# A change to a kernel

A Trainium2 kernel in raw Bass. Each change is traced through the code before it is run; then its result is given, and at the end why.

## The inputs

From the reference program:

~~~python
D_MODEL = 1024
BATCH = 1
SEQ = 512
DEPTH = 1
GLA_HEADS = 4
GLA_DK = 128
GLA_DV = 128
GLA_RANK = 16
GLA_TAU = 16.0
GLA_CHUNK = 64
CONV_CH = D_MODEL // 2
CONV_K = 3
SWA_Q_HEADS = 8
SWA_KV_HEADS = 2
SWA_HEAD_DIM = 64
SWA_WINDOW = 128
D_FF = 2816
FFN_CONV_K = 3
N_BRANCH = 3
EPS = 1e-6
MIX_SIZES = (
    GLA_HEADS * GLA_DK,
    GLA_HEADS * GLA_DK,
    GLA_HEADS * GLA_DV,
    GLA_HEADS * GLA_DV,
    GLA_RANK,
    CONV_CH,
    CONV_CH,
    CONV_CH,
    SWA_Q_HEADS * SWA_HEAD_DIM,
    SWA_KV_HEADS * SWA_HEAD_DIM,
    SWA_KV_HEADS * SWA_HEAD_DIM,
    N_BRANCH * D_MODEL,
)
D_IN_TOTAL = sum(MIX_SIZES)
DEPTH_2 = 2
ATTN_HEADS = 8
ATTN_HEAD_DIM = 64
ATTN_WIDTH = ATTN_HEADS * ATTN_HEAD_DIM
IDX_HEADS = 4
IDX_HEAD_DIM = 64
MAX_TOPK = 256
Q_BLOCK = 128
HGRN_HEADS = 4
HGRN_KEY_DIM = 128
HGRN_VAL_DIM = 128
HGRN_F_WIDTH = HGRN_HEADS * HGRN_KEY_DIM
HGRN_WIDTH = HGRN_HEADS * HGRN_VAL_DIM
HGRN_CHUNK = 64
D_FF_2 = -(-8 * D_MODEL // (3 * 256)) * 256
def setup_inputs(seed=0):
    out = dict(first_inputs(seed))
    for name, value in second_inputs(seed + 1).items():
        if name != "x":
            out[name + "_2"] = value
    return out
def setup_inputs(seed=0):
    import zlib
    import numpy as np
    out = dict(_drawn_inputs(seed))
    spreads = {}
    factors = {'gla_b_alpha': 8.0,
     'gla_norm_g': 7.172,
     'swa_sinks': 8.0,
     'g_ffn': 3.686,
     'norm_mix_2': 5.458,
     'norm_ffn_2': 4.767,
     'q_norm_2': 8.0,
     'k_norm_2': 8.0,
     'hgrn_norm_2': 8.0,
     'hgrn_lower_bound_2': 6.152}
    for name, (base, spread) in spreads.items():
        noise = np.random.default_rng([zlib.crc32(name.encode()), seed]).standard_normal(out[name].shape)
        drawn = base * np.exp(spread * noise) if base else spread * noise
        out[name] = __import__('jax').numpy.asarray(drawn.astype(out[name].dtype))
    for name, factor in factors.items():
        out[name] = (out[name] * factor).astype(out[name].dtype)
    return out
~~~

## The kernel

This version passes the check below. Parts that the changes do not touch are left out, as marked.

~~~python
from contextlib import ExitStack
import concourse.bass as bass
from concourse import mybir
import numpy as np
F32 = mybir.dt.float32
F32R = mybir.dt.float32r
I32 = mybir.dt.int32
U8 = mybir.dt.uint8
ALU = mybir.AluOpType
ACT = mybir.ActivationFunctionType
AX = mybir.AxisListType.X
P = 128
T = 512
NT = T // P
# ... lines 15 to 29 left out
HD = 64
LAYERS = 2
# ... lines 32 to 55 left out
K_ID, K_BLK, K_ROT, K_CAUS, K_DIST, K_INV = 0, 128, 256, 384, 512, 768
N_CONST = 769
N_SUM = LEVELS + 2
class Semaphores:
    def __init__(self, sem):
# ... lines 61 to 76 left out
        self.pair_full = sem("pair_full")
# ... lines 78 to 89 left out
        self.v_lo = sem("v_lo")
        self.pair_scaled = sem("pair_scaled")
        self.scale_done = sem("scale_done")
# ... lines 93 to 98 stand in the diff
        self.ln_done = sem("ln_done")
        self.lg_ready = sem("lg_ready")
        self.lg_T = sem("lg_T")
# ... lines 102 to 134 left out
        self.rope_done = sem("rope_done")
# ... lines 136 to 149 left out
        self.dve_chain = sem("dve_chain")
# ... lines 151 to 155 left out
def weight_panels(a):
    out = []
    def cols(w, c0, rows=None):
        r0, nk = rows or (0, w.shape[0] // P)
# ... lines 160 to 192 left out
    for l in range(LAYERS):
# ... lines 194 to 204 left out
CORE_UNITS = NT * H // 2
# ... lines 206 to 211 left out
SIDE_SPARSE = (2, [4] * NT)
SELECT_CORE, SELECT_POST = (8, 8), 9
HEAD_PAIRS = [(m, p) for m in range(NT) for p in range(AH // 2)]
SELECT_LATE = ((NT - 1) * TOPK // 8 - sum(SELECT_CORE) - SELECT_POST, (NT - 1) * AH // 2 - 1)
# ... lines 216 to 227 left out
def build_program(nc, a, out):
# ... lines 229 to 231 left out
    with ctx:
        def sb(name, shape, dt=F32):
            return ctx.enter_context(nc.sbuf_tensor(name, shape, dt))
# ... lines 235 to 241 left out
        tmp = [sb(f"tmp{i}", [P, 2, T]) for i in range(4)]
        const = sb("const", [P, N_CONST])
# ... lines 244 to 251 left out
        small = sb("small", [P, 64])
        cosT = sb("cosT", [P, T])
        sinT = sb("sinT", [P, T])
# ... lines 255 to 257 left out
        iw = sb("iw", [P, NT, 4])
        ident, blk, rot = const[:, K_ID:K_ID + P], const[:, K_BLK:K_BLK + P], const[:, K_ROT:K_ROT + P]
        causal = const[:, K_CAUS:K_CAUS + P]
        dist = const[:, K_DIST:K_DIST + 2 * P]
        psum = ctx.enter_context(nc.psum_tensor("psum", [P, 8, T], F32))
        pair = [psum[:, 0:2, :], psum[:, 2:4, :]]
        X = [psum[:, 4 + b, :] for b in range(4)]
        X4 = psum[:, 4:8, :]
        arena = (nc.sbuf_base + 31) // 32 * 32
        def at(name, kib, shape, dt=F32):
            return nc.alloc_sbuf_tensor_at(name, shape, dt, offset=arena + int(kib * 1024))
        wl = [nc.alloc_sbuf_tensor_at(f"wl{i}", [P, 2048], F32R, offset=ring + 8192 * i) for i in range(3)]
        brh = [at(f"brh{b}", k, [P, MC, T], F32R) for b, k in enumerate((0, 63, 16))]
        brl = [at(f"brl{b}", k + 8, [P, MC, T], F32R) for b, k in enumerate((0, 63, 16))]
# ... lines 272 to 274 left out
        gv = at("gv", 24, [P, NT, MIX])
# ... lines 276 to 291 left out
        sv = at("sv", 61, [P, NT, P])
        aq = at("aq", 49, [P, MC, T])
        ak = at("ak", 57, [P, MC, T])
        av = at("av", 65, [P, NT, MIX])
        iq = at("iq", 73, [P, 2, T])
        ik = at("ik", 77, [P, T])
        qk_pair = [aq[:, 0:2, :], aq[:, 2:4, :], ak[:, 0:2, :], ak[:, 2:4, :]]
# ... lines 299 to 306 left out
        silu1 = at("silu1", 12, [P, 2, T])
        bias2 = at("bias2", 42, [P, 3 * P])
        bias3 = at("bias3", 20, [P, 4 * P])
# ... lines 310 to 316 stand in the diff
        early = [at(f"early{i}", 24 + 4 * i, [P, 2, T]) for i in range(2)]
        late = [tmp[0], tmp[1]]
        fh = [at(f"fh{i}", 32 * i, [P, 8, T], F32R) for i in range(2)]
# ... lines 320 to 328 left out
        xtok = nc.alloc_sbuf_tensor_at("xtok", [P, NT, D], F32, offset=ul_at)
# ... lines 330 to 334 left out
        S = Semaphores(lambda name: ctx.enter_context(nc.semaphore(name)))
        x_in = [S.x_in0, S.x_in1]
        raw_in = [S.raw_in0, S.raw_in1, S.raw_in2]
# ... lines 338 to 343 stand in the diff
                self.at = {}
            def up(self, sem, by=1):
                self.at[sem.name] = self.at.get(sem.name, 0) + by
                return self.at[sem.name]
# ... lines 348 to 367 left out
        def _(pe):
            t = Turns()
            n = Place()
            mm = nc.tensor.matmul
# ... lines 372 to 375 left out
            def new_pair():
                if n.q >= 2:
                    pe.wait_ge(pair_free[n.q % 2], n.q // 2)
                n.q += 1
                return pair[(n.q - 1) % 2]
# ... lines 381 to 386 left out
            def products(dst, terms, first, last):
                todo = [xy for h, l, r, q in terms for xy in ((h, r), (h, q), (l, r))]
                for i, (x, y) in enumerate(todo):
                    ins = mm(dst, x, y, start=first and i == 0, stop=last and i == len(todo) - 1)
                return ins
            def project(xh, xl, offsets=(0, P), w=None):
                h, l = w or panel()
                dst = new_pair()
                nk = h.shape[1]
                if n.fresh:
                    for k in range(nk):
                        if n.fresh is not S.m_lo or k % 2 == 0:
                            pe.wait_ge(n.fresh, t.up(n.fresh))
                        for i, off in enumerate(offsets):
# ... lines 401 to 404 left out
                    ins.then_inc(S.pair_full, 1)
# ... lines 406 to 409 left out
                for i, off in enumerate(offsets):
                    for k0 in range(0, nk, 4):
# ... lines 412 to 414 left out
                        if i == len(offsets) - 1 and k0 + 4 >= nk:
                            ins.then_inc(S.pair_full, 1)
# ... lines 417 to 419 left out
            def project_tokens(width=256, xh=uh, xl=ul):
                h, l = panel()
                dst = new_pair()
# ... lines 423 to 425 left out
                for m in range(NT):
# ... lines 427 to 430 left out
                    if m == NT - 1:
                        ins.then_inc(S.pair_full, 1)
                        panel_end[n.p - 1] = n.q
                    yield
            def sum_squares():
                sums = 2 if n.final else 1
                pe.wait_ge(S.n_part, t.up(S.n_part, DC // 2 - 1))
                for b in range(sums):
                    mm(X[b], ones[:], sqsum[:, b, :], start=True, stop=False)
                t.up(S.n_square, DC // 2 - 1)
                for i in range(2):
                    pe.wait_ge(S.n_square, t.up(S.n_square))
                    for b in range(sums):
                        ins = mm(X[b], ones[:], tmp[1 + 2 * b][:, i, :], start=False, stop=(i == 1))
# ... lines 445 to 454 left out
            def core(side, total, logs=0):
# ... lines 456 to 469 left out
                for u in range(CORE_UNITS):
# ... lines 471 to 477 left out
                    for i in range(2):
# ... lines 479 to 482 left out
                        for b in range(3):
                            cols = slice(3 * P * b, 3 * P * (b + 1))
                            mm(X[1 + b][:, 0:3 * P], lth[:, u % 2, i, :], summask[:, cols], start=True, stop=False)
                            ins = mm(X[1 + b][:, 0:3 * P], ltl[:, u % 2, i, :], summask[:, cols], start=False, stop=True)
# ... lines 487 to 499 left out
                    for i in range(2):
                        h = 2 * hp + i
                        ins = mm(X[1][:, i * P:(i + 1) * P], gk[:, h, tok], gq[:, h, tok], start=True, stop=True)
                    for l in range(LEVELS):
                        pe.wait_ge(S.lev_ready, t.up(S.lev_ready))
                        for i in range(2):
                            ins = mm(level_scores(l)[:, i, :, :], dec[:, i, l, :], odd_blocks(dec[:, i, l, :], l),
# ... lines 507 to 531 left out
            def core_chunked(side, total):
# ... lines 533 to 541 left out
                for u in range(CORE_UNITS):
# ... lines 543 to 548 left out
                    for i in range(2):
                        mm(X[1 + i], lth[:, u % 2, i, :], csum[:], start=True, stop=False)
                        ins = mm(X[1 + i], ltl[:, u % 2, i, :], csum[:], start=False, stop=True)
# ... lines 552 to 564 left out
                    for c0, keys, queries in ((0, C_LEVEL, C_LEVEL), (2 * P, C_KEY, C_QUERY)):
                        pe.wait_ge(S.lev_ready, t.up(S.lev_ready))
                        for i in range(2):
                            ins = mm(X[3][:, c0 + i * P:c0 + (i + 1) * P], cdec[:, i, keys, :], cdec[:, i, queries, :],
# ... lines 569 to 577 left out
                    for i in range(2):
                        h = 2 * hp + i
                        ins = mm(X[0][:, i * P:(i + 1) * P], gv[:, m, h * P:(h + 1) * P], attT[:, i, :], start=True, stop=(m == 0))
                        if m > 0:
                            ins = mm(X[0][:, i * P:(i + 1) * P], state[:, h, :], cdec[:, i, C_CUM, :], start=False, stop=True)
                    ins.then_inc(S.out_done, 1)
                    for i in range(2):
                        h = 2 * hp + i
                        ins = mm(X[1][:, i * P:(i + 1) * P], kdt[:, i, :], gv[:, m, h * P:(h + 1) * P], start=True, stop=True)
# ... lines 587 to 591 left out
            def sum_heads():
                pe.wait_ge(S.g_square, t.up(S.g_square))
                for i in range(2):
                    ins = mm(X[i], ones[:], tmp[1][:, i, :], start=True, stop=True)
# ... lines 596 to 610 left out
            def attention(q, kof, vof, blocks, side, first_steps, side_steps, indexed=False):
                def qk(i):
# ... lines 613 to 616 left out
                    for e in range(2):
                        ins = mm(X[e][:, 0:(b1 - b0) * P], q[HD * e:HD * (e + 1), p, m * P:(m + 1) * P],
                                 kof(2 * p + e)[:, b0 * P:b1 * P], start=True, stop=True)
                    ins.then_inc(S.qk_done, 1)
                def turn_probs(i, heads):
# ... lines 622 to 624 left out
                    for at, e in enumerate(heads):
# ... lines 626 to 629 left out
                def pv(i):
# ... lines 631 to 636 left out
                    for b in range(b0, b1):
                        for e in range(2):
                            ins = mm(X[3][HD * e:HD * (e + 1), 0:P], vof(2 * p + e, b),
# ... lines 640 to 644 left out
                if indexed:
                    index(NT - 1)
                for i, (m, p) in enumerate(HEAD_PAIRS):
# ... lines 648 to 662 left out
            def index(m):
                for j in range(2):
                    dst = new_pair()
                    for i in range(2):
                        half = slice(HD * i, HD * (i + 1))
                        ins = mm(dst[:, i, 0:(m + 1) * P], iq[half, j, m * P:(m + 1) * P], ik[half, 0:(m + 1) * P],
                                 start=True, stop=True)
                    ins.then_inc(S.pair_full, 1)
# ... lines 671 to 699 left out
            def side_core_1():
                for _ in range(9):
                    yield from project(uh, ul)
                dst = new_pair()
                pe.wait_ge(S.sv_copied, 1)
                for m in range(NT):
# ... lines 706 to 738 stand in the diff
                yield
                yield from project_tokens()
                yield from project(uh, ul)
            pe.wait_ge(S.ident_in, 16)
            for c in range(DC):
# ... lines 744 to 754 left out
                for m in range(NT):
# ... lines 756 to 763 left out
            for c in range(MC):
                ins = mm(X[c], walpha[:, c * P:(c + 1) * P], gaT[:], start=True, stop=True)
# ... lines 766 to 772 left out
            attention(sq, lambda h: sk[HD * (h % 2):HD * (h % 2 + 1), h // 4, :],
                      lambda h, b: sv[:, b, HD * (h // 4):HD * (h // 4 + 1)], lambda m: (max(m - 1, 0), m + 1),
# ... lines 775 to 778 left out
            for l in range(LAYERS):
                opening(BARE_MIX_2, final=(l == 0))
                if l == 0:
# ... lines 782 to 788 stand in the diff
                side = merge(0)
                indexed_post(side, SIDE_POST_2)
                attention(aq, lambda h: ak[HD * (h % 2):HD * (h % 2 + 1), h // 2, :],
                          lambda h, b: av[:, b, HD * h:HD * (h + 1)], lambda m: (0, m + 1),
# ... lines 793 to 797 left out
            for i in range(2 * NT):
                m, half = i // 2, i % 2
                if i >= 4:
                    pe.wait_ge(S.y_out, t.up(S.y_out))
                for c in range(4):
                    ins = nc.tensor.transpose(X[i % 4][:, c * P:(c + 1) * P], xT[:, 4 * half + c, m * P:(m + 1) * P], ident)
# ... lines 804 to 814 stand in the diff
                        sp.dma_start(xtok[:, :, cols], a["x"][0].rearrange("(n p) d -> p n d", p=P)[:, :, cols]).then_inc(x_in[half], 16)
                if p == 2:
                    sp.dma_start(mrow[:], a["c_masks"]).then_inc(S.masks_in, 16)
                    sp.dma_start(posi[:], a["positions_2"].partition_broadcast(P)).then_inc(S.masks_in, 16)
            for n in range(NT):
                sp.wait_ge(S.y_out, 2 * n + 2)
                sp.dma_start(out[0, n * P:(n + 1) * P, :], xtok[:, n, :]).then_inc(S.out_stored, 16)
            sp.wait_ge(S.out_stored, 16 * NT)
# ... lines 823 to 834 left out
        def _(act):
            t = Turns()
            n = Place()
            fn = nc.scalar.activation
            def ahead(end=n_panels, done=0):
                while n.hi < end and (n.hi < 3 or panel_end[n.hi - 3] < n.q + done):
                    p = n.hi
                    nk, width = panels[p][1:3]
                    act.wait_ge(raw_in[p % 3], 16 * (p // 3 + 1))
                    nc.scalar.copy(wh[p % 3][:, 0:nk * width], raw[p % 3][:, 0:nk * width]).then_inc(S.hi_done, 1)
                    n.hi += 1
            def next_pair():
                n.q += 1
                return pair[(n.q - 1) % 2]
            def evict(dst, tokens=None, **kw):
# ... lines 850 to 854 left out
                act.wait_ge(S.pair_full, n.q)
                fn(dst, src, ACT.Copy, **kw).then_inc(pair_free[(n.q - 1) % 2], 1)
                ahead()
# ... lines 858 to 861 left out
            def passed(steps):
                yield from wait_steps(steps - 1)
                next_pair()
                ahead()
                yield
            def full():
# ... lines 868 to 871 left out
                act.wait_ge(S.pair_full, n.q)
                return 0
            def squares(g, first=False, final=None):
# ... lines 875 to 881 left out
                def high(s):
                    for c in (2 * s, 2 * s + 1):
                        fn(vh[:, c, :], xT[:, c, :], ACT.Copy, scale=g(c)).then_inc(S.v_hi, 1)
                if first:
                    ahead(1)
                for s in range(DC // 2):
# ... lines 888 to 892 left out
                    else:
                        next_pair()
                        ahead()
# ... lines 896 to 910 left out
                ahead(3 if first else n_panels, done=1)
            def roots(bare, final=False, turns=None):
                act.wait_ge(S.n_summed, t.up(S.n_summed))
                fn(root[:], X[0], ACT.Sqrt, bias=small[:, 0:1], scale=1.0 / D).then_inc(S.n_root, 1)
                if final:
                    act.wait_ge(S.n_ratio, t.up(S.n_ratio))
                    fn(root[:], scale[:], ACT.Sqrt, bias=small[:, 0:1], scale=1.0 / D).then_inc(S.n_root, 1)
                n.bare = bare
                return shadow(turns or SHADOW[bare, final])
            def shadow(turns):
                c = 0
                for turn in turns:
                    for _ in range(turn):
# ... lines 924 to 937 left out
            def core(scale, side, total):
                def copy_logs(u):
                    act.wait_ge(S.lg_T, t.up(S.lg_T))
                    fn(lth[:, u % 2, :, :], X[0][:, 0:2 * P].rearrange("p (h f) -> p h f", h=2), ACT.Copy,
# ... lines 942 to 958 left out
            def core_chunked(scale, side, total):
                def copy_logs(u):
                    act.wait_ge(S.lg_T, t.up(S.lg_T))
                    fn(lth[:, u % 2, :, :], X[0][:, 0:2 * P].rearrange("p (h f) -> p h f", h=2), ACT.Copy,
# ... lines 963 to 977 left out
            def mean_square(x, src, scale, signal):
                fn(x, src, ACT.Identity, bias=small[:, 0:1], scale=scale).then_inc(signal, 1)
# ... lines 980 to 986 left out
            def silu_gate(dst):
                src = next_pair()
                act.wait_ge(S.pair_full, n.q)
# ... lines 990 to 1010 left out
            def rectify(m, j):
                src = next_pair()
                act.wait_ge(S.pair_full, n.q)
                fn(index_tiles(m)[j], src[:, :, 0:(m + 1) * P], ACT.Relu).then_inc(pair_free[(n.q - 1) % 2], 1)
                ahead()
# ... lines 1016 to 1037 left out
            def attention(blocks, sink, side, first_steps, side_steps):
# ... lines 1039 to 1061 left out
                if not sink:
                    rectify(NT - 1, 0)
                    rectify(NT - 1, 1)
                for i, (m, p) in enumerate(HEAD_PAIRS):
# ... lines 1066 to 1076 left out
            def halve(s):
                act.wait_ge(S.y_added, t.up(S.y_added))
                fn(uh[:, 2 * s:2 * s + 2, :], merged[:, 2 * s:2 * s + 2, :], ACT.Copy, scale=0.5).then_inc(S.m_hi, 1)
            def merge(gates, last=False):
                for j in range(2):
                    for i in range(2):
                        yield from wait_steps(3)
                        src = next_pair()
                        act.wait_ge(S.pair_full, n.q)
# ... lines 1086 to 1088 left out
                        ahead()
# ... lines 1090 to 1101 left out
            def ffn(conv, opened, g=None, final=None):
                for step, third in FFN_STEPS:
# ... lines 1104 to 1111 left out
                    for i in range(i0, i0 + THIRDS[third]):
                        if conv:
                            for part in range(2):
# ... lines 1115 to 1117 left out
                                for c in range(2):
                                    ch = part * FC + 2 * i + c
                                    ins = fn(tmp[part][:, c, :], src[:, c, :], ACT.Copy, scale=fconv[:, 2, ch:ch + 1])
                                ins.then_inc(S.f_tap, 1)
                                ahead(done=late)
# ... lines 1123 to 1125 left out
                        else:
# ... lines 1127 to 1130 left out
                            ahead()
# ... lines 1132 to 1136 left out
                            ahead()
# ... lines 1138 to 1140 left out
            def side_core_1():
# ... lines 1142 to 1147 left out
                for j in range(2):
                    yield from evict(sq[:, 2 * j:2 * j + 2, :], scale=HD ** -0.5)
                yield from wait_steps(3)
                src = next_pair()
                act.wait_ge(S.pair_full, n.q)
                fn(tmp[0][:, 0, :], src[:, 1, :], ACT.Copy).then_inc(S.sv_copied, 1)
                ahead()
                yield
                src = next_pair()
                act.wait_ge(S.pair_full, n.q)
                fn(sv[:].rearrange("p m c -> p (m c)"), src[:, 0, :], ACT.Copy).then_inc(pair_free[(n.q - 1) % 2], 1)
                ahead()
                yield
            def side_core_2():
                def squared(j):
                    src = next_pair()
                    act.wait_ge(S.pair_full, n.q)
                    fn(qksq[:], src, ACT.Square).then_inc(S.squared, 1)
                    fn(qk_pair[j], src, ACT.Copy).then_inc(pair_free[(n.q - 1) % 2], 1)
                    ahead()
                def rooted(j):
                    src = next_pair()
                    mean = n.q - 1
                    act.wait_ge(S.pair_full, n.q)
                    if j > 0:
# ... lines 1173 to 1181 stand in the diff
                    inverse_root(tmp[0][:]).then_inc(S.r_root, 1)
                yield from passed(2)
# ... lines 1184 to 1194 stand in the diff
                    yield from wait_steps(3)
                    squared(j)
                    yield
# ... lines 1198 to 1213 left out
            def rows(r, src):
                src = src.rearrange("a (c p) -> (a c) p", p=P)
                loads.append((vrow[r:r + src.shape[0], :], src))
# ... lines 1217 to 1226 left out
            for r, src in ((V_QN, a["q_norm_2"]), (V_KN, a["k_norm_2"])):
                for half in range(2):
                    loads.append((vrow[r:r + LAYERS, HD * half:HD * (half + 1)], src))
# ... lines 1230 to 1237 left out
            ahead(4, done=1)
# ... lines 1239 to 1244 left out
            fn(sinT[:], tmp[3][:, 0, :], ACT.Sin)
            fn(cosT[:], tmp[3][:, 1, :], ACT.Sin)
            fn(small[:, 1:5], small[:, 11:15], ACT.Sigmoid)
            fn(small[:, 5:9], small[:, 15:19], ACT.Sigmoid).then_inc(S.trig_done, 1)
# ... lines 1249 to 1265 left out
            ffn(True, roots(BARE_CONV), lambda c: small[:, 32 + c:33 + c], V_GFIN)
            for l in range(LAYERS):
                opened = roots(BARE_MIX_2, l == 0)
                for j in range(2):
# ... lines 1270 to 1272 left out
                    if l > 0:
                        ahead()
                    ta, tb = tmp[2 * j], tmp[2 * j + 1]
                    if l == 0:
# ... lines 1277 to 1279 left out
                        ahead(done=1)
# ... lines 1281 to 1285 left out
                    ahead()
# ... lines 1287 to 1290 left out
                    ahead(done=int(l == 0))
# ... lines 1292 to 1298 left out
                if l == 0:
                    act.wait_ge(S.scale_cols, 1)
                for j in range(2):
                    if l == 0:
                        src = next_pair()
                        act.wait_ge(S.pair_full, n.q)
                        for m in range(NT):
                            ins = fn(gv[:, m, 256 * j:256 * j + 256], src[:, m // 2, 256 * (m % 2):256 * (m % 2) + 256], ACT.Copy,
                                     scale=small[:, 40 + m:41 + m])
                        ins.then_inc(pair_free[(n.q - 1) % 2], 1)
                        ahead()
# ... lines 1310 to 1319 left out
                ffn(False, roots(BARE_FFN), gains(V_NMIX + DC * (l + 1)) if l + 1 < LAYERS else None)
        @block.vector
        def _(dve):
            t = Turns()
            n = Place()
            v = nc.vector
            def next_pair():
                n.q += 1
                return pair[(n.q - 1) % 2]
# ... lines 1329 to 1338 left out
            def gather(s, final=False):
                dve.wait_ge(S.n_square, t.up(S.n_square))
                for b in range(2 if final else 1):
                    a = tmp[s % 2 + 2 * b]
                    signal = S.dve_chain if final and b == 0 else S.n_part
                    if s == 0:
                        v.tensor_tensor(sqsum[:, b, :], a[:, 0, :], a[:, 1, :], ALU.add).then_inc(signal, 1)
                    else:
                        v.tensor_tensor(sqsum[:, b, :], sqsum[:, b, :], a[:, 0, :], ALU.add).then_inc(S.dve_chain, 1)
                        dve.wait_ge(S.dve_chain, t.up(S.dve_chain))
                        v.tensor_tensor(sqsum[:, b, :], sqsum[:, b, :], a[:, 1, :], ALU.add).then_inc(signal, 1)
# ... lines 1350 to 1357 left out
            def full(clipped=None):
                dve.wait_ge(S.pair_full, n.q)
                if n.bare:
# ... lines 1361 to 1363 left out
                    v.tensor_tensor(src, src, scale[:].unsqueeze(1).to_broadcast([P, 2, T]), ALU.mult).then_inc(signal, 1)
# ... lines 1365 to 1542 left out
            def attention(blocks, sink, side, first_steps, side_steps, selection=None):
# ... lines 1544 to 1571 left out
                def back(i):
                    st = stat[:, 8 * (i % 2):8 * (i % 2) + 8]
                    dve.wait_ge(S.prob_done, t.up(S.prob_done))
                    if sink:
                        v.tensor_tensor(st[:, 4:6], st[:, 4:6], st[:, 6:8], ALU.add).then_inc(S.dve_chain, 1)
# ... lines 1577 to 1579 left out
                    v.tensor_copy(inverse[:].rearrange("p (e d) -> p e d", e=2),
                                  st[:, 0:2].unsqueeze(2).to_broadcast([P, 2, HD])).then_inc(S.inverted, 1)
# ... lines 1582 to 1594 left out
                for i, (m, p) in enumerate(HEAD_PAIRS):
# ... lines 1596 to 1614 left out
            def merge(gates, first=False, last=False):
                for j in range(2):
# ... lines 1617 to 1623 left out
                    for s in range(2):
                        yield
                        src = next_pair()
                        dve.wait_ge(S.pair_full, n.q)
                        acc = merged[:, 4 * j + 2 * s:4 * j + 2 * s + 2, :]
                        dst = acc if first else tmp[3][:]
                        v.scalar_tensor_tensor(dst, gates[s][:], 1.0, src, ALU.add, ALU.mult).then_inc(pair_free[(n.q - 1) % 2], 1)
                        dve.wait_ge(pair_free[(n.q - 1) % 2], (n.q - 1) // 2 + 1)
                        if not first:
                            signal = S.y_added if last else S.dve_chain
                            v.tensor_tensor(acc, acc, tmp[3][:], ALU.add).then_inc(signal, 1)
# ... lines 1635 to 1641 left out
            def residual(g=None, final=False):
                for s in range(DC // 2):
                    src = next_pair()
                    dve.wait_ge(S.pair_full, n.q)
                    x = xT[:, 2 * s:2 * s + 2, :]
                    if g and s == DC // 2 - 1:
                        v.tensor_tensor(x[:, 0, :], x[:, 0, :], src[:, 0, :], ALU.add).then_inc(S.half_added, 1)
                        dve.wait_ge(S.half_added, t.up(S.half_added))
                        x, src = x[:, 1, :], src[:, 1, :]
                    v.tensor_tensor(x, x, src, ALU.add).then_inc(pair_free[(n.q - 1) % 2], 1)
# ... lines 1652 to 1656 left out
            def taps(y, x, w, ch):
                v.scalar_tensor_tensor(y[:, 1:T], x[:, 0:T - 1], w(1, ch), y[:, 1:T], ALU.mult, ALU.add).then_inc(S.dve_chain, 1)
                dve.wait_ge(S.dve_chain, t.up(S.dve_chain))
                return v.scalar_tensor_tensor(y[:, 2:T], x[:, 0:T - 2], w(0, ch), y[:, 2:T], ALU.mult, ALU.add)
# ... lines 1661 to 1700 left out
            def score_keys(m):
                sc = scores[m - 1]
                for j in range(2):
                    next_pair()
                    dve.wait_ge(pair_free[(n.q - 1) % 2], (n.q - 1) // 2 + 1)
                    for i in range(2):
# ... lines 1707 to 1710 left out
                        else:
                            v.scalar_tensor_tensor(sc, r, wt, sc, ALU.mult, ALU.add).then_inc(signal, 1)
                        dve.wait_ge(signal, t.up(signal))
                own = sc[:, m * P:]
                v.tensor_tensor(own, own, causal, ALU.add).then_inc(S.dve_chain, 1)
# ... lines 1716 to 1727 left out
            def select_all():
                for m in range(1, NT):
                    yield from select(m)
            def side_core_1():
                w = lambda k, ch: vec[:, V_CONV + 4 * k + ch:V_CONV + 4 * k + ch + 1]
                for j in range(2):
                    yield from wait_steps(3)
                    src = next_pair()
                    dve.wait_ge(S.pair_full, n.q)
# ... lines 1737 to 1741 left out
                    dve.wait_ge(S.pair_full, n.q)
# ... lines 1743 to 1752 left out
                    dve.wait_ge(S.pair_full, n.q)
# ... lines 1754 to 1763 left out
                dve.wait_ge(S.pair_full, n.q)
                v.tensor_copy(sk[0:HD, 0, :], src[0:HD, 0, :])
                v.tensor_copy(sk[HD:P, 0, :], src[0:HD, 0, :])
                v.tensor_copy(sk[0:HD, 1, :], src[HD:P, 0, :])
                dve.wait_ge(S.sv_copied, 1)
                v.tensor_copy(sk[HD:P, 1, :], src[HD:P, 0, :]).then_inc(pair_free[(n.q - 1) % 2], 1)
# ... lines 1770 to 1788 stand in the diff
                    v.tensor_tensor(qk_pair[j], qk_pair[j], tmp[3][:], ALU.mult).then_inc(S.r_normed, 1)
                    dve.wait_ge(S.r_normed, t.up(S.r_normed))
                yield
                src = next_pair()
                dve.wait_ge(S.pair_full, n.q)
                v.tensor_copy(ik[0:HD, :], src[0:HD, 0, :])
                v.tensor_copy(ik[HD:P, :], src[0:HD, 0, :])
                v.tensor_copy(iwT, src[HD:HD + 4, 0, :]).then_inc(pair_free[(n.q - 1) % 2], 1)
                dve.wait_ge(pair_free[(n.q - 1) % 2], (n.q - 1) // 2 + 1)
                yield
                v.tensor_tensor(ikcos[:], ik[:], cosT[:], ALU.mult).then_inc(S.dve_chain, 1)
                dve.wait_ge(S.dve_chain, t.up(S.dve_chain))
                yield
                yield from wait_steps(2)
                next_pair()
# ... lines 1804 to 1815 stand in the diff
                dve.wait_ge(pair_free[queries % 2], queries // 2 + 1)
                v.tensor_tensor(iq[:], iq[:], cosT[:].unsqueeze(1).to_broadcast([P, 2, T]), ALU.mult).then_inc(S.dve_chain, 1)
                dve.wait_ge(S.dve_chain, t.up(S.dve_chain))
                v.tensor_tensor(iq[:], iq[:], tmp[2][:], ALU.add).then_inc(S.rope_done, 1)
                dve.wait_ge(S.rope_done, t.up(S.rope_done))
                yield
                next_pair()
# ... lines 1823 to 1829 stand in the diff
                    yield
                    normed(j)
                    next_pair()
# ... lines 1833 to 1839 left out
                yield from wait_steps(3)
                next_pair()
                take_on(selection, SELECT_CORE[1])
# ... lines 1843 to 1852 stand in the diff
            dve.wait_ge(S.dve_chain, t.up(S.dve_chain))
            def copy_x(s):
                for c in (2 * s, 2 * s + 1):
# ... lines 1856 to 1869 left out
            v.tensor_tensor(small[:, 32:40], vec[:, V_GFIN:V_GFIN + DC], vec[:, V_NMIX:V_NMIX + DC], ALU.mult).then_inc(S.dve_chain, 1)
# ... lines 1871 to 1880 left out
            for j in range(2):
                next(opened)
                src = next_pair()
                dve.wait_ge(S.pair_full, n.q)
                v.tensor_tensor(gk[:, 2 * j:2 * j + 2, :], src, scale[:].unsqueeze(1).to_broadcast([P, 2, T]),
# ... lines 1886 to 1900 left out
            dve.wait_ge(S.pair_full, n.q)
# ... lines 1902 to 1904 left out
            v.tensor_tensor(small[:, 11:15], lb1, lb0, ALU.subtract).then_inc(S.dve_chain, 1)
            dve.wait_ge(S.dve_chain, t.up(S.dve_chain))
            v.tensor_tensor(small[:, 15:19], lb0, lb1, ALU.subtract).then_inc(S.dve_chain, 1)
            dve.wait_ge(S.dve_chain, t.up(S.dve_chain))
# ... lines 1909 to 1914 stand in the diff
            v.tensor_scalar(angle, tmp[2][:, 0, :], const[:, K_INV:K_INV + 1], None, ALU.mult).then_inc(S.dve_chain, 1)
            dve.wait_ge(S.dve_chain, t.up(S.dve_chain))
            v.tensor_scalar(turns, angle, 1.0 / (2 * np.pi), MAGIC, ALU.mult, ALU.add).then_inc(S.dve_chain, 1)
# ... lines 1918 to 1920 left out
            for part in TWO_PI:
                v.scalar_tensor_tensor(angle, turns, -part, angle, ALU.mult, ALU.add).then_inc(S.dve_chain, 1)
# ... lines 1923 to 1927 left out
            v.scalar_tensor_tensor(turns, angle, float(np.pi / 2), turns, ALU.add, ALU.add).then_inc(S.dve_chain, 1)
# ... lines 1929 to 1934 left out
            for j in range(2):
                dve.wait_ge(S.soft_done, t.up(S.soft_done))
                for i in range(2):
                    c = 2 * j + i
                    v.tensor_scalar(tmp[2 * j + 1][:, i, :], X[c], vec[:, V_GLAB + c:V_GLAB + c + 1], 0.0,
                                           ALU.add, ALU.min).then_inc(S.dve_chain, 1)
# ... lines 1941 to 1949 left out
            gain_first = lambda c: small[:, 32 + c:33 + c]
            residual(gains(V_GFFN))
            ffn(True, roots(gains(V_GFFN), BARE_CONV), gain_first, True)
            v.tensor_scalar(small[:, 1:5], small[:, 1:5], 2.0 ** -60, None, ALU.max).then_inc(S.dve_chain, 1)
            dve.wait_ge(S.dve_chain, t.up(S.dve_chain))
            for l in range(LAYERS):
                opened = roots(gain_first if l == 0 else gains(V_NMIX + DC * l), BARE_MIX_2, l == 0)
                for j in range(2):
# ... lines 1958 to 1962 left out
                    else:
                        full()
                        dve.wait_ge(pair_free[(n.q - 1) % 2], (n.q - 1) // 2 + 1)
                        for i in range(2):
                            c = 2 * j + i
                            lo, span = small[:, 1 + c:2 + c], small[:, 5 + c:6 + c]
                            signal = S.decay_up if i else S.dve_chain
                            v.tensor_scalar(ta[:, i, :], ta[:, i, :], span, lo, ALU.mult, ALU.add).then_inc(signal, 1)
                            dve.wait_ge(signal, t.up(signal))
                        for i in range(2):
                            c = 2 * j + i
                            span = small[:, 5 + c:6 + c]
                            v.tensor_scalar(gk[:, c, :], tb[:, i, :], span, None, ALU.mult).then_inc(S.dve_chain, 1)
                            dve.wait_ge(S.dve_chain, t.up(S.dve_chain))
                    next(opened)
                    next_pair()
# ... lines 1979 to 1991 stand in the diff
                    next_pair()
                for c in range(DC if l == 0 else 0):
                    v.scalar_tensor_tensor(xT[:, c, :], xT[:, c, :], vec[:, V_GFIN + c:V_GFIN + c + 1], scale1[:],
                                           ALU.mult, ALU.mult).then_inc(S.dve_chain, 1)
                    dve.wait_ge(S.dve_chain, t.up(S.dve_chain))
                dve.wait_ge(S.pair_full, n.q)
# ... lines 1998 to 2006 left out
                ffn(False, roots(gains(V_NFFN + DC * l), BARE_FFN), gains(V_NMIX + DC * (l + 1)) if l + 1 < LAYERS else None)
            for i in range(2 * NT):
# ... lines 2009 to 2016 left out
def shape_constants():
# ... lines 2018 to 2021 left out
    c[:, K_BLK:K_BLK + P] = i[:, None] // HD == i[None, :] // HD
    half = HD // 2
    for o in range(P):
        if o % HD < half:
# ... lines 2026 to 2030 left out
    c[:, K_DIST:K_DIST + 2 * P] = np.where((d >= 0) & (d < P), d, FAR)
    c[:, K_INV] = (10000.0 ** (-(2.0 * (i % half)) / HD)).astype(f)
# ... lines 2033 to 2050 left out
def kernel(**inputs):
# ... lines 2052 to 2056 left out
    given.update(zip(("c_const", "c_masks"), shape_constants()))
    for name, x in given.items():
        arrays[f"in_{name}"] = x
        aps[name] = nc.dram_tensor(f"in_{name}", x.shape, mybir.dt.from_np(x.dtype), kind="ExternalInput").ap()
# ... lines 2061 to 2064 left out
~~~

## The check

Each version is built for the chip and then run in the instruction-level simulator with its race detector on. The run must end, and the outputs must be finite and agree with the reference within bounds. A version can fail by a data race, a semaphore race, a deadlock, NaN or inf, wrong values, a read of memory that it has not written, or a refusal by the build. The simulator fills memory that was never written with NaN and refuses most reads of bytes that still belong to an earlier tile.

## Change 1, to the kernel above

~~~diff
--- before.py
+++ after.py
@@ -93,6 +93,7 @@
         self.scale_T = sem("scale_T")
         self.scale_cols = sem("scale_cols")
         self.g_mean = sem("g_mean")
+        self.turned = sem("turned")
         self.alpha_done = sem("alpha_done")
         self.soft_done = sem("soft_done")
         self.decay_up = sem("decay_up")
@@ -310,7 +311,6 @@
         iwT = at("iwT", 65, [P, T])[HD:HD + 4, :]
         ikcos = at("ikcos", 67, [P, T])
         qksq = at("qksq", 69, [P, 2, T])
-        rot_gain = [const[:, K_DIST + i * P:K_DIST + (i + 1) * P] for i in range(2)]
         prob = [tmp[0], tmp[1]]
         probT = [tmp[2][:], at("probT1", 18, [P, 2, 2 * T])[:, :, 0:T]]
         merged = at("merged", 32, [P, DC, T])
@@ -338,6 +338,7 @@
         pair_free = [S.pair_free0, S.pair_free1]
         panel_end = [0] * n_panels
         low_after = {}
+        turn_after = {}
         block = ctx.enter_context(nc.Block())
         class Turns:
             def __init__(self):
@@ -706,33 +707,23 @@
                     ins = nc.tensor.transpose(dst[:, 0, m * P:(m + 1) * P], tmp[0][:, 0, m * P:(m + 1) * P], ident)
                 ins.then_inc(S.pair_full, 1)
                 yield
-            def turn(src, by):
-                dst = new_pair()
-                for i in range(src.shape[1]):
-                    ins = mm(dst[:, i, :], by, src[:, i, :], start=True, stop=True)
-                ins.then_inc(S.pair_full, 1)
             def side_core_2():
                 yield from project(uh, ul, (0,))
                 yield from project(uh, ul)
-                queries = n.q - 1
+                turn_after[n.p - 1] = (-1, n.q - 1)
                 dst = new_pair()
-                mm(dst[:, 0, :], rot, ik[:], start=True, stop=True)
                 for m in range(NT):
                     ins = nc.tensor.transpose(dst[:, 1, 4 * m:4 * m + 4], iwT[:, m * P:(m + 1) * P], ident[HD:HD + 4, HD:HD + 4])
                 ins.then_inc(S.pair_full, 1)
-                pe.wait_ge(pair_free[queries % 2], queries // 2 + 1)
-                turn(iq, rot)
                 yield
                 for j in range(4):
                     yield from project(uh, ul)
-                    mine = n.q - 1
+                    turn_after[n.p - 1] = (j, n.q - 1)
                     dst = new_pair()
                     pe.wait_ge(S.squared, t.up(S.squared))
                     for i in range(2):
                         ins = mm(dst[:, i, :], blk, qksq[:, i, :], start=True, stop=True)
                     ins.then_inc(S.pair_full, 1)
-                    pe.wait_ge(pair_free[mine % 2], mine // 2 + 1)
-                    turn(qk_pair[j], rot_gain[j // 2])
                     yield
                 yield from project_tokens()
                 index(1)
@@ -782,7 +773,7 @@
                     pe.wait_ge(S.scale_done, 1)
                     for m in range(NT):
                         ins = nc.tensor.transpose(X[2][:, m * P:(m + 1) * P], scale[:, m * P:(m + 1) * P], ident)
-                    ins.then_inc(S.scale_T, 1)
+                    mm(X[3][:, 0:5], rot, small[:, 45:50], start=True, stop=True).then_inc(S.scale_T, 1)
                 for _ in range(2):
                     finish(project_tokens(xh=vh, xl=vl) if l == 0 else project_tokens())
                 core(side_core_2(), SIDE_CORE_2, 2 * l)
@@ -804,11 +795,28 @@
                 ins.then_inc(S.y_T, 1)
         @block.sync
         def _(sp):
+            t = Turns()
+            def turn_halves(dst, src):
+                for c in range(0, P, HD):
+                    sp.dma_start(dst[c:c + HD // 2], src[c + HD // 2:c + HD]).then_inc(S.turned, 16)
+                    sp.dma_start(dst[c + HD // 2:c + HD], src[c:c + HD // 2]).then_inc(S.turned, 16)
             sp.dma_start(const[:], a["c_const"]).then_inc(S.ident_in, 16)
             for p, (src, nk, width) in enumerate(panels):
                 if p >= 3:
                     sp.wait_ge(S.pair_full, panel_end[p - 3])
                 sp.dma_start(wview(raw, p), src).then_inc(raw_in[p % 3], 16)
+                if p - 3 in turn_after:
+                    j, q = turn_after[p - 3]
+                    sp.wait_ge(pair_free[q % 2], q // 2 + 1)
+                    if j < 0:
+                        sp.wait_ge(pair_free[(q - 1) % 2], (q - 1) // 2 + 1)
+                        turn_halves(tmp[1][:, 0, :], ik[:])
+                        turn_halves(tmp[2][:], iq[:])
+                    else:
+                        sp.wait_ge(S.rope_done, t.up(S.rope_done))
+                        if j == 3:
+                            t.up(S.rope_done)
+                        turn_halves(tmp[2][:], qk_pair[j])
                 if p == 0:
                     for half in range(2):
                         cols = slice(D // 2 * half, D // 2 * (half + 1))
@@ -1173,9 +1181,8 @@
                         act.wait_ge(S.r_normed, t.up(S.r_normed))
                     else:
                         act.wait_ge(S.rope_done, t.up(S.rope_done))
+                        t.up(S.rope_done, 4)
                     mean_square(tmp[1][:], src, 1.0 / HD, pair_free[mean % 2])
-                    ahead()
-                    next_pair()
                     ahead()
                     act.wait_ge(pair_free[mean % 2], mean // 2 + 1)
                     logarithm(tmp[0][:], tmp[1][:])
@@ -1184,11 +1191,8 @@
                 yield from evict(iq[:])
                 src = next_pair()
                 act.wait_ge(S.pair_full, n.q)
-                fn(tmp[1][:, 0, :], src[:, 0, :], ACT.Copy)
                 fn(iw[:].rearrange("p m h -> p (m h)"), src[:, 1, 0:4 * NT], ACT.Copy,
                    scale=1.0 / 16).then_inc(pair_free[(n.q - 1) % 2], 1)
-                ahead()
-                next_pair()
                 ahead()
                 yield
                 for j in range(4):
@@ -1770,19 +1774,18 @@
                 yield
                 yield from passed(1)
             def side_core_2(l, selection):
-                def sine(dst):
-                    src = next_pair()
-                    dve.wait_ge(S.pair_full, n.q)
-                    v.tensor_tensor(dst, src, sinT[:].unsqueeze(1).to_broadcast([P, 2, T]),
-                                    ALU.mult).then_inc(pair_free[(n.q - 1) % 2], 1)
-                    dve.wait_ge(pair_free[(n.q - 1) % 2], (n.q - 1) // 2 + 1)
+                def sine(c, copies):
+                    dve.wait_ge(S.turned, t.up(S.turned, 16 * copies))
+                    v.scalar_tensor_tensor(tmp[2][:], tmp[2][:], small[:, c:c + 1], sinT[:].unsqueeze(1).to_broadcast([P, 2, T]),
+                                           ALU.mult, ALU.mult).then_inc(S.dve_chain, 1)
+                    dve.wait_ge(S.dve_chain, t.up(S.dve_chain))
                 def cosines(j):
                     x = qk_pair[j]
                     v.scalar_tensor_tensor(x, x, gains_of(l)[j // 2], cosT[:].unsqueeze(1).to_broadcast([P, 2, T]),
                                            ALU.mult, ALU.mult).then_inc(S.dve_chain, 1)
                     dve.wait_ge(S.dve_chain, t.up(S.dve_chain))
-                    v.tensor_tensor(x, x, tmp[2][:], ALU.add).then_inc(S.dve_chain, 1)
-                    dve.wait_ge(S.dve_chain, t.up(S.dve_chain))
+                    v.tensor_tensor(x, x, tmp[2][:], ALU.add).then_inc(S.rope_done, 1)
+                    dve.wait_ge(S.rope_done, t.up(S.rope_done))
                 def normed(j):
                     dve.wait_ge(S.r_root, t.up(S.r_root))
                     newton(tmp[1][:], tmp[0][:])
@@ -1804,12 +1807,12 @@
                 queries = n.q - 1
                 yield
                 next_pair()
-                turned = n.q - 1
-                sine(tmp[2][:])
+                weights = n.q - 1
+                sine(54, 8)
                 yield
                 yield from wait_steps(2)
-                dve.wait_ge(pair_free[turned % 2], turned // 2 + 1)
-                v.tensor_tensor(ik[:], tmp[1][:, 0, :], sinT[:], ALU.mult).then_inc(S.dve_chain, 1)
+                dve.wait_ge(pair_free[weights % 2], weights // 2 + 1)
+                v.scalar_tensor_tensor(ik[:], tmp[1][:, 0, :], small[:, 54:55], sinT[:], ALU.mult, ALU.mult).then_inc(S.dve_chain, 1)
                 dve.wait_ge(S.dve_chain, t.up(S.dve_chain))
                 v.tensor_tensor(ik[:], ik[:], ikcos[:], ALU.add).then_inc(S.dve_chain, 1)
                 dve.wait_ge(S.dve_chain, t.up(S.dve_chain))
@@ -1823,7 +1826,7 @@
                 yield
                 for j in range(4):
                     next_pair()
-                    sine(tmp[2][:])
+                    sine(50 + 2 * l + j // 2, 4)
                     yield
                     yield from wait_steps(2)
                     cosines(j)
@@ -1843,10 +1846,6 @@
                 yield
             def gains_of(l):
                 return small[:, 9 + l:10 + l], vech[:, V_KN + l:V_KN + l + 1]
-            def turns_with_gains(l):
-                for by, g in zip(rot_gain, gains_of(l)):
-                    v.tensor_scalar(by, rot, g, None, ALU.mult).then_inc(S.dve_chain, 1)
-                    dve.wait_ge(S.dve_chain, t.up(S.dve_chain))
             v.memset(ones[:], 1.0).then_inc(S.dve_chain, 1)
             dve.wait_ge(S.dve_chain, t.up(S.dve_chain))
             v.memset(small[:, 0:1], EPS).then_inc(S.dve_chain, 1)
@@ -1909,6 +1908,12 @@
             for l in range(LAYERS):
                 v.tensor_scalar(small[:, 9 + l:10 + l], vech[:, V_QN + l:V_QN + l + 1], -HD ** -0.5, None, ALU.mult).then_inc(S.dve_chain, 1)
                 dve.wait_ge(S.dve_chain, t.up(S.dve_chain))
+            for l in range(LAYERS):
+                for i, g in enumerate(gains_of(l)):
+                    v.tensor_copy(small[:, 45 + 2 * l + i:46 + 2 * l + i], g).then_inc(S.dve_chain, 1)
+                    dve.wait_ge(S.dve_chain, t.up(S.dve_chain))
+            v.memset(small[:, 49:50], 1.0).then_inc(S.dve_chain, 1)
+            dve.wait_ge(S.dve_chain, t.up(S.dve_chain))
             angle, turns = tmp[3][:, 0, :], tmp[3][:, 1, :]
             v.tensor_copy(tmp[2][:, 0, :], posi[:]).then_inc(S.dve_chain, 1)
             dve.wait_ge(S.dve_chain, t.up(S.dve_chain))
@@ -1979,13 +1984,15 @@
                     full()
                 if l == 0:
                     dve.wait_ge(S.scale_T, 1)
-                    v.tensor_copy(small[:, 40:44], X[2].rearrange("p (m t) -> p m t", m=NT)[:, :, 0]).then_inc(S.scale_cols, 1)
+                    v.tensor_copy(small[:, 40:44], X[2].rearrange("p (m t) -> p m t", m=NT)[:, :, 0]).then_inc(S.dve_chain, 1)
+                    dve.wait_ge(S.dve_chain, t.up(S.dve_chain))
+                    v.tensor_copy(small[:, 50:55], X[3][:, 0:5]).then_inc(S.scale_cols, 1)
+                    dve.wait_ge(S.scale_cols, 1)
                     next(opened)
                 for j in range(2 if l == 0 else 0):
                     dve.wait_ge(S.soft_done, t.up(S.soft_done))
                     v.tensor_tensor(lg[:, 2 * j:2 * j + 2, :], tmp[2 * j + 1][:], tmp[2 * j][:], ALU.subtract).then_inc(S.dve_chain, 1)
                     dve.wait_ge(S.dve_chain, t.up(S.dve_chain))
-                turns_with_gains(l)
                 v.memset(small[:, 31:32], 0.0).then_inc(S.lg_ready, 1)
                 dve.wait_ge(S.lg_ready, t.up(S.lg_ready))
                 for _ in range(2):
~~~

### Trace

1. Hunks in order.
   - Semaphore `turned` is added. `rot_gain`, an alias of the `dist` columns, goes. `turn_after` is added.
   - PE `side_core_2` loses the `rot` and `rot_gain` matmuls, and one pair after the queries plus one pair per `j`.
   - At layer 0, PE adds a [P,5] matmul into X[3] that carries `scale_T`.
   - SP gets partition-swapping SBUF DMAs into tmp[1] and tmp[2].
   - ACT drops a `next_pair` in `rooted` and in the `iw` step, plus the copy into tmp[1], and adds `t.up(S.rope_done, 4)`.
   - DVE `sine` works in place on tmp[2] with a scalar column. `cosines` signals `rope_done`. small columns 45:50 and 50:55 are filled. `turns_with_gains` goes.

2. Do the three engines still number the pairs alike?
   - PE: ik = q0, iq = q0+1, weights = q0+2, then project and mean for each j, then the tokens.
   - ACT: `passed(2)` takes q0, `evict(iq[:])` takes q0+1, and the iw source takes q0+2. Each j then has `squared` and `rooted`.
   - DVE: the ik source, then `queries`, then `weights`. One `next_pair` follows for project 0, and in the loop one for the mean and one after `normed(j)`.
   - `sine` used to hold the extra `next_pair` and no longer does. Five pairs leave each engine per layer, so the numbering agrees.

3. Removed waits. PE's wait for iq or qk_pair[j] eviction reappears on SP: `sp.wait_ge(pair_free[q % 2], q // 2 + 1)`, with q recorded as `n.q - 1` right after the project. For j = -1, q-1 is the ik pair, and SP waits for that too. The iwT transpose still needs DVE's copy. `new_pair()` for q0+2 waits for q0 to be freed, and the copy of iwT carries that increment.

4. Count of `turned`. `turn_halves` runs c = 0 and 64, two DMAs each, so four DMAs (64 counts). The j = -1 case calls it twice: 128, matching `sine(54, 8)`, which waits 16*8. Each j adds 64, matching `sine(..., 4)`. A layer ends at 384 and the second at 768.
   - Could a later DMA's partial increments satisfy an earlier wait? The DMA page warns of this when DMAs in flight share a semaphore.
   - The j=0 copies wait for the `rope_done` of the iq add, which DVE issues after its wait for 128. The j=1 copies wait for `cosines(0)`, after the wait for 192. Each wait asks for the full sum of everything issued so far, so no partial count can pass it.

5. Count of `rope_done`. DVE increments once for iq and four times in `cosines`, so five per layer.
   - SP: j=0 waits 1, j=1 waits 2, j=2 waits 3, j=3 waits 4, then steps to 5. Layer 1 starts at 6.
   - ACT: waits 1 at j=0, steps to 5, and waits 6 in layer 1.
   - DVE waits at each of its own increments. All agree.

6. Buffers under the DMAs.
   - tmp[2]: the j=0 copies overwrite it after the iq add has read it (`rope_done` 1). The j=1 copies follow the `cosines(0)` add (`rope_done` 2).
   - qk_pair[j]: SP reads it after ACT's Copy. DVE first writes it in `cosines(j)`, which follows `sine` and its wait on `turned`.
   - ik: `ikcos` only reads it. The overwrite of ik comes after the wait for 128. iq is multiplied later still.
   - tmp[1]: DVE reads it for ik before the iq add, and ACT's `mean_square` waits for `rope_done` before writing there.
   - Earlier readers of tmp[1] and tmp[2] are the DVE lg subtraction and, in layer 1, DVE and possibly ACT work on `ta` and `tb`. SP waits for later instructions on both engines (the ik copy on DVE, the iq evict on ACT), and both queues are strict FIFO.

7. Can SP now deadlock? With T the iq panel, the turn for T follows the load of T+3, and qk_j is panel T+1+j with its turn at T+4+j.
   - While SP waits there, loads from T+5+j on are held back. What it waits for is `squared(j)` and `cosines(j-1)`.
   - `cosines(j-1)` needs the copies of turn j-1, already issued.
   - PE can run through panel T+4+j before it misses a load. The awaited work needs only qk_j, T+1+j.
   - ACT's `ahead` waits for raw T+5+j only once `panel_end[T+2+j] < n.q`, that is in `rooted(j+1)`. Before its `ahead`, that waits for `r_normed` from `normed(j)`, after `cosines(j)`. By then SP has passed turn j.
   - At the iw step, `ahead` asks for T+3, loaded before the first turn. In `rooted(0)` it asks for T+4, behind turn -1 only. That turn needs the ik copy and iq evict, both done.
   - For j=3, panel T+8 waits behind `cosines(2)`, earlier than anything asking for it. No cycle appears. The producer of the low halves is left out.

8. Arithmetic. The old product gave, for output row o, the sum over k of rot[k,o]·g[k]·x[k], which has one nonzero k, the other half of the 64-row head. The swapped copies put x[k] on row o. The matmul `rot` against small[:,45:50] gives rot[k,o]·g[k] on row o, so the gain comes from the source row, as before.
   - Columns: 45,46 are q,k of layer 0; 47,48 of layer 1; 49 is 1.0. They land in 50..54.
   - `sine(50 + 2 * l + j // 2, 4)` gives 50,50,51,51, then 52,52,53,53. Column 54 is the plain sign, used for iq and ik.
   - Is the query factor -HD**-0.5 in both halves? `cosines` uses gains_of(l)[0] and column 45 copies the same value.

9. The layer-0 matmul. X[3][:, 0:5] is one bank with start=True, both operands F32. small 45:50 was written by DVE during setup, each write waited for, and PE has waited for `scale_done` since.
   - Moving `scale_T` from the transposes to this matmul is sound: the TensorE page says matmuls complete in program order, so X[2] is ready as well.
   - DVE reads X[2], then X[3], before incrementing `lg_ready`. PE's core writes to X[1..3] consume logs copied after that point.
   - ACT's wait `S.scale_cols, 1` fires on the second copy, after DVE waited for the first through `dve_chain`.
   - Columns 50:55 are first read in `sine`, after DVE waited for `scale_cols`.

10. Operand legality. `scalar_tensor_tensor` takes tmp[2], a [P,1] scalar and sinT broadcast, all in SBUF from partition 0. The PSUM copy has a single input. The DMAs move F32 to F32 in 32-partition blocks with the partition in dim 0, so no partition-stepping trap arises. `small` is 64 wide, so 54 fits. Other uses of columns 45 to 54 may sit in omitted lines; the printed ones use 0 to 19, 31 to 43.

11. Side-step counts: PE, ACT and DVE yields are unchanged, so `wait_steps` alignment stays. `sine(j)` still depends on the same ACT eviction, now through SP instead of PE.

12. Weighing. No printed line yields a fault. The riskiest new access is SP's overwrite of tmp[2] with swapped halves while DVE may still use the previous j. It is closed by `sp.wait_ge(S.rope_done, t.up(S.rope_done))` together with `cosines` incrementing `rope_done` on its final add. What remains is omitted code: other users of small 45:55 and the low-half path beside SP's new waits. A pass is the forecast.

Verdict before the run: it passes the check (chance of passing: 84 in 100).

### Result

The version passed the check. It also gave the right result on a Trainium2 chip.

## Why change 1 passed

A near version deadlocked:

~~~text
DeadlockException: Deadlock detected!
simulate(): machine quiescent with 10 timeline(s) still parked — deadlock:
  Core 0: DVE waits for SP, SP waits for DVE.
  Core 0: DVE is stuck at I-18008 (TensorScalarPtr, kernel.py:1777): turned (Sem135) is 320 and must be >= 384. SP I-13137 (DMACopy, kernel.py:801) would add 16, but SP is stuck at it; 27 more instructions would add to it.
  Core 0: SP is stuck at I-13137 (DMACopy, kernel.py:801): rope_done (Sem175) is 4 and must be >= 5. DVE I-18037 (TensorTensor, kernel.py:1785) would add 1, but comes 17 instructions after I-18008, where DVE is stuck; 5 more instructions would add to it.
[cut]
~~~

From that version to this one:

~~~diff
--- before.py
+++ after.py
@@ -814,5 +814,7 @@
                         turn_halves(tmp[2][:], iq[:])
                     else:
-                        sp.wait_ge(S.rope_done, t.up(S.rope_done, 2 if j == 3 else 1))
+                        sp.wait_ge(S.rope_done, t.up(S.rope_done))
+                        if j == 3:
+                            t.up(S.rope_done)
                         turn_halves(tmp[2][:], qk_pair[j])
                 if p == 0:
~~~

The easiest break is in SP's wait before the last swap of a layer. DVE raises `rope_done` once for iq and once in each of four `cosines`, five per layer. The swap for j = 3 needs tmp[2] free of `cosines(2)`, which is count 4. `cosines(3)` cannot come first, because `sine` waits on `turned` for the copies of that same swap.

This version does `sp.wait_ge(S.rope_done, t.up(S.rope_done))`, a wait for 4, and only then `if j == 3: t.up(S.rope_done)`. The fifth increment is thereby counted without being waited for, and layer 1 starts at 6.

The near version asked for `t.up(S.rope_done, 2 if j == 3 else 1)`. Since `up` returns the new value, j = 3 waited for 5. The message shows that cycle: SP is stuck at `DMACopy` I-13137 with `rope_done` 4 of 5, and DVE at I-18008 with `turned` 320 of 384. The 320 is 128 + 3·64, and the missing 64 are the four copies that SP holds. The rule comes from the code and the message: a wait may not ask for an increment whose producer needs what the waiter issues next.

The trace in hindsight. The forecast was right. Step 5 decided it: j = 0 to 3 wait for 1, 2, 3, 4, then the count steps to 5 and layer 1 starts at 6. Step 7 adds that the j = 3 swap waits behind `cosines(2)`. The near run's 320, 384, 4 and 5 fit the counts of steps 4 and 5.

Step 10 is false in "the printed ones use 0 to 19, 31 to 43": the low group ends at column 18, as `small[:, 15:19]` stops there.

Steps 7, 10 and 12 left doubts on omitted lines, the low halves and other users of columns 45 to 54. The pass shows no fault there in the simulator, and the chip run gave the right result. Step 12 named the tmp[2] overwrite and not the cycle, though the same wait governs both.

To carry over. When work moves to another queue and its waits share a running counter, check at the last trip of each group that the wait counts only increments that do not need the work behind it, and that any skipped increment is added after the wait.
